# A change to a kernel

A Trainium2 kernel in raw Bass. Each change is traced through the code before it is run; then its result is given, and at the end why.

## The inputs

From the reference program:

~~~python
D_MODEL = 1024
BATCH = 1
SEQ = 256
DEPTH = 1
N_HEADS_ATTN = 8
HEAD_DIM = 64
ATTN_WIDTH = N_HEADS_ATTN * HEAD_DIM
IDX_HEADS = 8
IDX_DIM = 32
TOPK_MAX = 256
Q_BLOCK = 128
CONV_WIDTH = D_MODEL - ATTN_WIDTH
CONV_GROUPS = 8
CONV_K = 3
MIX_WIDTH = ATTN_WIDTH + CONV_WIDTH
ROPE_THETA = 500000.0
ROPE_DIM = HEAD_DIM // 4
D_FF = ((-(-8 * D_MODEL // 3)) + 255) // 256 * 256
DEEPNORM_ALPHA = (2.0 * DEPTH) ** 0.25
DEEPNORM_BETA = (8.0 * DEPTH) ** -0.25
EPS = 1e-5
NEG_INF = -1e30
IN_SPLITS = (ATTN_WIDTH, HEAD_DIM, HEAD_DIM, IDX_HEADS * IDX_DIM, IDX_DIM, IDX_HEADS,
             CONV_WIDTH, CONV_WIDTH, CONV_WIDTH)
IN_COLS = sum(IN_SPLITS)
DEPTH_2 = 2
N_MIXERS = 4
N_PER_MIXER = tuple((DEPTH_2 - m + N_MIXERS - 1) // N_MIXERS for m in range(N_MIXERS))
PLE_DIM = 256
ROPE_THETA_2 = 10000.0
EPS_2 = 1e-6
D_FF_2 = (-((-8 * D_MODEL) // 3) + 255) // 256 * 256
GLA_HEADS = 4
GLA_DK = D_MODEL // 2
GLA_DV = D_MODEL
GLA_HK = GLA_DK // GLA_HEADS
def setup_inputs(seed=0):
    out = dict(first_inputs(seed))
    for name, value in second_inputs(seed + 1).items():
        if name != "x":
            out[name + "_2"] = value
    return out
def setup_inputs(seed=0):
    import zlib
    import numpy as np
    out = dict(_drawn_inputs(seed))
    spreads = {}
    factors = {'ple_norm_2': 5.684,
     'gla_b_gate_f_2': 8.0,
     'gla_b_gate_b_2': 8.0,
     'diff_g_q_2': 3.644,
     'diff_g_k_2': 3.703,
     'diff_lam_q1_2': 2.864,
     'diff_lam_k1_2': 5.567,
     'diff_lam_k2_2': 6.176,
     'diff_g_sub_2': 2.796}
    for name, (base, spread) in spreads.items():
        noise = np.random.default_rng([zlib.crc32(name.encode()), seed]).standard_normal(out[name].shape)
        drawn = base * np.exp(spread * noise) if base else spread * noise
        out[name] = jnp.asarray(drawn.astype(out[name].dtype))
    for name, factor in factors.items():
        out[name] = (out[name] * factor).astype(out[name].dtype)
    return out
~~~

## The kernel

This version passes the check below. Parts that the changes do not touch are left out, as marked.

~~~python
from contextlib import ExitStack
import numpy as np
import concourse.bass as bass
from concourse import mybir
F32 = mybir.dt.float32
F32R = mybir.dt.float32r
ALU = mybir.AluOpType
ACT = mybir.ActivationFunctionType
AX = mybir.AxisListType.X
P = 128
T = 256
D = 1024
KT = D // P
# ... lines 14 to 21 left out
EPS1, EPS2 = 1e-5, 1e-6
GH, GDK, GDV = 4, 128, 256
# ... lines 24 to 38 left out
    at, n = {}, 0
    for name, k in rows:
        at[name] = n
# ... lines 42 to 76 left out
    def __init__(self, name, n, cols, tiles, dmas, by="split", loop=False, ahead=True, ring=True,
                 slot=None):
        self.name, self.n, self.cols, self.tiles, self.dmas = name, n, cols, tiles, dmas
# ... lines 80 to 119 left out
        ph.next = next((q for q in phases[n + 1:] if q.split), None) if ph.ahead else None
# ... lines 121 to 123 left out
class At:
# ... lines 125 to 132 left out
    def lin(self, base, per):
        return base + self.i * per if self.it is None else self.it * (2 * per) + (base + (1 + self.b) * per)
# ... lines 135 to 146 left out
def wait(eng, sem, value):
    if not isinstance(value, int) or value > 0:
        eng.wait_ge(sem, value)
class Steps:
    def __init__(self, eng, own):
        self.eng, self.own, self.n = eng, own, {}
    def seen(self, sem, k=1):
        self.n[sem.name] = self.n.get(sem.name, 0) + k
    def next(self, sem, k=1):
        self.seen(sem, k)
        self.eng.wait_ge(sem, self.n[sem.name])
    def again(self, sem=None, less=0):
        sem = sem or self.own
        wait(self.eng, sem, self.n.get(sem.name, 0) - less)
    def did(self, ins, sem=None):
        sem = sem or self.own
        self.seen(sem)
        ins.then_inc(sem, 1)
    def link(self, ins, sem=None):
        self.did(ins, sem)
        self.again(sem)
class Banks:
# ... lines 169 to 173 left out
    def claim(self, b, sem):
        self.settle(b)
        self.n[sem.name] = self.n.get(sem.name, 0) + 1
        self.last[b.name] = (sem, self.n[sem.name])
        return self.n[sem.name]
# ... lines 179 to 181 left out
def build(nc, a, out):
    ctx = ExitStack()
    with ctx:
# ... lines 185 to 188 left out
        place = {}
        def sb(name, words, dt=F32, at=None):
            o = taken[0] if at is None else at
            if at is None:
                taken[0] += (words + 7) // 8 * 8
            assert o + words <= ARENA, (name, o + words)
            place[name] = o
            return nc.alloc_sbuf_tensor_at(name, [P, words], dt, offset=BASE + 4 * o)
# ... lines 197 to 200 left out
        ones = sb("ones", P)
# ... lines 202 to 215 left out
        res = sb("res", KT * T)
# ... lines 217 to 219 left out
        mean = sb("mean", T)
        sq_sum = sb("sq_sum", T)
        rstd = sb("rstd", T + 2)
        work = sb("work", 2048)
        acthi, actlo = sb("acthi", FT * T, F32R), sb("actlo", FT * T, F32R)
        U = place["acthi"]
        xin, pin = sb("xin", 2048, at=place["work"]), sb("pin", 1024, at=U + 9600)
# ... lines 227 to 232 stand in the diff
        upad = sb("upad", 4 * (T + 2), at=U + 5376)
        conv = sb("conv", 4 * T, at=U + 6408)
        mixed = sb("mixed", KT * T, at=U + 7432)
        relu = sb("relu", 2 * 384, at=U + 9480)
        score, kept = sb("score", 384, at=U + 10248), sb("kept", 384, at=U + 10632)
        mix_sq = sb("mix_sq", KT * T, at=U)
        W = place["work"]
# ... lines 240 to 246 left out
        xlo = sb("xlo", KT * T, F32R, at=place["om"])
# ... lines 248 to 256 left out
        g_sq = sb("g_sq", 2048, at=place["olo"])
        g_rs = sb("g_rs", 1024, at=U + 8192)
        O = place["om"]
# ... lines 260 to 262 left out
        g_z = sb("g_z", T, at=place["mean"])
# ... lines 264 to 269 left out
        o_tok = sb("o_tok", 2048, at=O)
        G = [ctx.enter_context(nc.psum_tensor(f"gemm{i}", [P, 512], F32)) for i in range(4)]
        X = [ctx.enter_context(nc.psum_tensor(f"aux{i}", [P, 512], F32)) for i in range(4)]
        def sem(name):
            return ctx.enter_context(nc.semaphore(name))
        landed = [sem("landed0"), sem("landed1")]
        side_in = sem("side_in")
        late_scaled, sq_added = sem("late_scaled"), sem("sq_added")
        res_in, mod_set = sem("res_in"), sem("mod_set")
        c_in, early_in = sem("c_in"), [sem("early_in0"), sem("early_in1")]
        params_in, gates_in, const_in, x_in = sem("params_in"), sem("gates_in"), sem("const_in"), sem("x_in")
        set_zero = sem("set_zero")
        hi_ready, lo_ready = sem("hi_ready"), sem("lo_ready")
        scaled_by_c, pool_summed, dve_summed = sem("scaled_by_c"), sem("pool_summed"), sem("dve_summed")
        z_done = sem("z_done")
        tile_done = sem("tile_done")
        dve_read = sem("dve_read")
        act_step, dve_step, pool_step = sem("act_step"), sem("dve_step"), sem("pool_step")
        setup_t, c_ready_t, c_ready, p_in = sem("setup_t"), sem("c_ready_t"), sem("c_ready"), sem("p_in")
        lam_sum, lam_exp = sem("lam_sum"), sem("lam_exp")
# ... lines 290 to 297 stand in the diff
            sem("v_src"), sem("gc_ready"), sem("idx_done"), sem("relu_done"), sem("idx_acc"))
        mixed_ready, mod_done, mod_read = sem("mixed_ready"), sem("mod_done"), sem("mod_read")
        score_done, score_read, max_ready, exp_done, prob_ready = (
            sem("score_done"), sem("score_read"), sem("max_ready"), sem("exp_done"), sem("prob_ready"))
        trans_done, pt_ready, pv_done, pv_read = sem("trans_done"), sem("pt_ready"), sem("pv_done"), sem("pv_read")
# ... lines 303 to 326 left out
        def tl(buf, t, n=1, w=T):
            if isinstance(t, int):
                return buf[:, t * w:(t + n) * w]
            return buf[:, bass.ds(t * w, n * w)]
        def bc(ap, n):
            w = ap.shape[1]
            return ap.rearrange("p (r n) -> p r n", r=1).to_broadcast([P, n, w])
        def v3(ap, n):
            return ap.rearrange("p (r n) -> p r n", r=n)
# ... lines 336 to 357 left out
        def down(w):
# ... lines 359 to 373 left out
        sources = {
# ... lines 375 to 377 left out
            "out0": columns(a["w_out"][0], 0),
            "gate_up0": gate_up(a["w_gate"][0], 0, a["w_up"][0], 0), "down0": down(a["w_down"][0]),
            "gla_z": z_slab,
# ... lines 381 to 385 left out
        for k in (1, 2):
            f_in, w_p = a["ffn_w_in_2"][k - 1], a["ple_w_proj_2"][k - 1]
            sources[f"gate_up{k}"] = gate_up(f_in, 0, f_in, F)
            sources[f"down{k}"] = down(a["ffn_w_out_2"][k - 1])
            sources[f"ple_proj{k}"] = lambda i, slot, w_p=w_p: [(flat(slot, 2, D), kmaj(w_p, 0, D))]
            sources[f"ple_gate{k}"] = columns(a["ple_w_gate_2"][k - 1], 0)
        def bank_of(ph, at, t):
            if ph.tiles == 2:
                return (G[t], 72) if ph.name == "in_v" else (G[2 * at.parity + t], 512)
            if ph.tiles == 8:
                return (G + X[1:])[t % 7], T
            return G[at.parity if ph.tiles == 1 else t], T
        def quarters(ph, t):
            early = {1: (4,), 2: (2, 2), 4: (1, 1, 1, 1) if ph.name[:3] == "in_" else (2, 2, 0, 0), 8: (4,) + 7 * (0,)}
            each = early[ph.tiles]
            return range(sum(each[:t]), sum(each[:t + 1]))
        def follow(ph, at):
            if at.it is not None:
                return ph, At(at.i + 1, at.it, at.b + 1)
# ... lines 405 to 410 stand in the diff
        def _(sp):
            sp.dma_start(rows_c[0:KT, :], a["c"][0].rearrange("(r n) -> r n", n=P)).then_inc(c_in, 16)
            sp.dma_start(ident, a["shape_constants"][:, 0:P]).then_inc(c_in, 16)
            for ph in PHASES:
                if ph.by == "pool":
                    continue
                if not ph.ring:
# ... lines 418 to 420 left out
                    for dst, src in sources[ph.name](0, early[i]):
                        sp.dma_start(dst, src).then_inc(early_in[i], 16)
                    if i == 1:
                        sp.dma_start(v3(xin[:, :], 2), a["x"][0].rearrange("(t p) n -> p t n", p=P)).then_inc(x_in, 16)
# ... lines 425 to 435 left out
            for tt in range(TT):
                sp.wait_ge(out_read, 2 * (tt + 1))
                sp.dma_start(out[0, tt * P:(tt + 1) * P, :], tl(o_tok, tt, w=D)).then_inc(stored, 16)
            sp.wait_ge(stored, 16 * TT)
        @block.gpsimd
        def _(pool):
            me = Steps(pool, pool_step)
            me.did(pool.memset(ones[:, :], 1.0), set_zero)
            me.did(pool.memset(eps[:, 0:1], EPS1), set_zero)
            me.did(pool.memset(eps[:, 1:2], EPS2), set_zero)
            def rope_cosines(r):
                src, tiles, cos = ((2, (0, 1), "cos_q"), (4, (2, 3), "cos_q"), (8, (4, 7), None), (8, (5, 6), "cos_i"))[r]
# ... lines 448 to 450 left out
                if cos:
                    me.did(pool.tensor_tensor(v3(tl(rope_out, tiles[0], 2), 2), v3(tl(rope_in, tiles[0], 2), 2),
                                              bc(C(cos, T), 2), ALU.mult), rope_cos)
# ... lines 454 to 458 left out
            for t in range(KT):
                me.did(pool.tensor_scalar(tl(om, t), tl(res, t), mod[:, 8 + t:9 + t], mod[:, t:t + 1],
                                          ALU.mult, ALU.add), om_ready)
# ... lines 462 to 464 left out
            def sum_slab(i):
# ... lines 466 to 468 left out
                me.link(pool.tensor_tensor(w[:, 0:2048], w[:, 0:2048], w[:, 2048:4096], ALU.add))
                me.link(pool.tensor_tensor(w[:, 0:1024], w[:, 0:1024], w[:, 1024:2048], ALU.add))
                wait(pool, mod_done, half_free(i))
                pool.wait_ge(olo_ready, KT)
                me.did(pool.tensor_tensor(tl(macc, mod_half(i), w=512), w[:, 0:512], w[:, 512:1024], ALU.add), pool_summed)
# ... lines 474 to 486 left out
            def ffn(k):
                ph = PH[f"gate_up{k}"]
                n0 = FT * k
                def body(at):
                    for j in range(2):
                        n = at.lin(n0 + j, 2)
                        t = at.lin(j, 2)
                        wait(pool, silu_done, n + 1)
                        wait(pool, up_in, n + 1)
                        wait(pool, actlo_ready, n - 1)
                        pool.tensor_tensor(tl(prod, j), tl(sg, j), tl(ut, j), ALU.mult).then_inc(prod_done, 1)
                        if not (isinstance(t, int) and t == 0):
                            wait(pool, acthi_ready, n)
                            pool.tensor_tensor(tl(actlo, t - 1), tl(prod, 1 - j), tl(acthi, t - 1).bitcast(F32),
                                               ALU.subtract).then_inc(actlo_ready, 1)
                rounds(pool, ph, body)
# ... lines 503 to 509 stand in the diff
                me.next(sq_ready, 2)
                me.did(pool.tensor_tensor(sq_sum[:, :], tl(sq, 0), tl(sq, 1), ALU.add))
                for t in range(2, KT):
                    me.next(sq_ready)
                    me.again()
                    ins = pool.tensor_tensor(sq_sum[:, :], sq_sum[:, :], tl(sq, t), ALU.add)
                    me.did(ins) if t < KT - 1 else me.did(ins, squares_summed)
            def add_square(m, a0, slots, parity, n=None):
                wait(pool, sq_added, m + a0)
                src = tl(slots, parity)
                if isinstance(m, int) and m == 0:
                    pool.tensor_copy(sq_sum[:, :], src).then_inc(sq_added, 1)
                else:
                    last = isinstance(m, int) and m == KT - 1
                    pool.tensor_tensor(sq_sum[:, :], sq_sum[:, :], src, ALU.add).then_inc(
                        squares_summed if last else sq_added, 1)
            def sum_squares_early(name):
                n, a0, ph = me.n.get(sq_ready.name, 0), me.n.get(sq_added.name, 0), PH[name]
                def body(at):
                    for t in range(ph.tiles):
                        m = at.lin(t, ph.tiles)
                        pool.wait_ge(sq_ready, m + (n + 1))
                        add_square(m, a0, dsq, t % 2 if ph.tiles > 1 else at.parity)
                rounds(pool, ph, body)
                me.seen(sq_ready, KT)
                me.seen(sq_added, KT - 1)
                me.seen(squares_summed)
            def ple(k):
                a0 = me.n.get(sq_added.name, 0)
                for t in range(KT):
# ... lines 540 to 545 left out
                    if k == 1:
                        for m in {KT - 1: (t - 2, t - 1, t)}.get(t, (t - 2,) if t >= 2 else ()):
                            me.next(sq_ready)
                            add_square(m, a0, gsq, m % 2)
                if k == 1:
                    me.seen(sq_added, KT - 1)
                    me.seen(squares_summed)
            def late_tiles(n):
                pool.wait_ge(sd_ready, (5, 6)[n])
                for t in (4, 6):
                    me.did(pool.tensor_tensor(v3(tl(res, t, 2), 2), v3(tl(res, t, 2), 2), bc(rstd[:, 0:T], 2),
                                              ALU.mult), late_scaled)
            late_tiles(0)
            ffn(0)
            late_tiles(1)
            skip_squares("gla_z")
            sum_squares()
            pool.wait_ge(z_ready, 1)
            for d in range(2):
                me.link(pool.memset(seg[d][:, :], 1.0))
                edge = 0 if d == 0 else CH - 1
                me.did(pool.memset(v3(seg[d][:, :], 16)[:, :, edge:edge + 1], 0.0), seg_ready)
# ... lines 568 to 570 left out
            for h in range(GH):
# ... lines 572 to 574 left out
            skip_squares("gate_up1")
# ... lines 576 to 579 left out
            for r in range(8):
# ... lines 581 to 584 left out
                me.did(pool.tensor_tensor(v3(d_t1[:, :], 2), v3(tl(buf, t, 2), 2), bc(C("cos_d", T), 2),
                                          ALU.mult), qk_cos)
            skip_squares("gate_up2")
# ... lines 588 to 592 left out
        def _(act):
# ... lines 594 to 609 left out
            for n, bank in enumerate((X[0], X[1], X[2], G[1])):
                me.next(setup_t)
                me.did(act.activation(tl(res, n, w=512), bank[:, :], ACT.Copy), res_in)
# ... lines 613 to 623 left out
            def ahead(ph, at, q):
# ... lines 625 to 627 left out
                if q == 0:
                    wait(act, tile_done, at.lin(ph.tile0, ph.tiles))
                split(*nxt, q)
            def high_and_square(m, o, a0, src, hi, slots, parity):
                wait(act, om_ready, m + (o + 1))
                act.activation(tl(hi, m), src, ACT.Copy).then_inc(ohi_ready, 1)
                wait(act, sq_added, m + (a0 - 1))
                act.activation(tl(slots, parity), tl(res, m), ACT.Square).then_inc(sq_ready, 1)
            def next_seen():
                for sem_ in (om_ready, ohi_ready, sq_ready):
                    me.seen(sem_, KT)
                me.seen(sq_added, KT - 1)
            def prep(order=range(KT), free=None, squares=False, then=None, hi=ohi):
                if free:
                    wait(act, tile_done, free)
                for t in order:
# ... lines 644 to 647 left out
                    if squares:
                        me.did(act.activation(tl(sq, t), tl(res, t), ACT.Square), sq_ready)
            def root(bank, n, scale, e, dst, done=stat_done, ready=sd_ready):
                me.next(done)
                me.link(act.activation(dst, bank[:, 0:n], ACT.Ln, bias=eps[:, e:e + 1], scale=scale))
                me.did(act.activation(dst, dst, ACT.Exp, scale=-0.5), ready)
            def roots(pairs, scale, e, done=stat_done, ready=sd_ready):
                for bank, dst in pairs:
                    me.next(done)
                    me.did(act.activation(dst, bank[:, :], ACT.Ln, bias=eps[:, e:e + 1], scale=scale))
                me.again()
                for bank, dst in pairs:
                    me.did(act.activation(dst, dst, ACT.Exp, scale=-0.5), ready)
            def squares(groups, src, buf):
                for g in groups:
                    me.next(mixed_ready, 2)
                    me.did(act.activation(tl(buf, 2 * g, 2), tl(src, 2 * g, 2), ACT.Square), sq_ready)
            def group_root(groups, src, buf, scale, e, banks, then=None):
# ... lines 666 to 668 left out
                roots([(banks[n], tl(buf, 2 * g, 2)) for n, g in enumerate(groups)], scale, e)
            act.wait_ge(set_zero, 3)
            for q in range(4):
                split(PH["in_q"], At(0), q)
            act.wait_ge(mod_set, 1)
            me.again(res_in)
            for t in range(KT):
# ... lines 676 to 681 stand in the diff
                    bank, n = bank_of(ph, at, t)
                    kw = {"scale": scale_of(t)} if scale_of else {}
                    me.did(act.activation(dst_of(at, t), bank[:, 0:n], ACT.Copy, **kw), sem_)
                return one
            def gemm(name, one=None, after=None):
                ph = PH[name]
                def body(at):
                    for t in range(ph.tiles):
                        for q in quarters(ph, t):
                            ahead(ph, at, q)
                        if one:
                            one(ph, at, t)
                        if after:
                            after(at, t)
                rounds(act, ph, body)
            def scale_by_c(i):
                ph = PH[f"ada{i}"]
                act.wait_ge(side_in, 16 * (POOL_SLABS.index(i) + 1))
                for k in range(KT):
                    w = raw[ph.slot][:, 512 * k:512 * (k + 1)]
                    ins = act.activation(w, w, ACT.Copy, scale=c_act[:, k:k + 1])
# ... lines 703 to 705 left out
            me.did(act.activation(lam[:, 2:4], lam[:, 0:2], ACT.Exp), lam_exp)
# ... lines 707 to 720 left out
            for i in range(NH + 1):
                if i < NH:
                    me.next(max_ready)
                    for qt, (c0, n) in enumerate(((0, P), (P, 2 * P))):
                        ap = logit[:, 384 * (i % 2) + c0:384 * (i % 2) + c0 + n]
                        ins = act.activation(ap, ap, ACT.Exp, bias=neg_max[:, 2 * (i % 2) + qt:2 * (i % 2) + qt + 1],
# ... lines 727 to 735 left out
                    if i >= 3:
                        act.wait_ge(pv_done, i - 2)
                    me.did(act.activation(tl(prob_t, (i - 1) % 2, w=384), G[2 + (i - 1) % 2][:, 0:384],
                                          ACT.Copy), pt_ready)
# ... lines 740 to 751 stand in the diff
                    if t < KT:
                        me.did(act.activation(tl(res, t), tl(res, t), ACT.Identity, bias=b[:, t:t + 1],
                                              scale=g[:, t:t + 1]), res_ready)
                    if squares and t:
                        me.again(res_ready, less=int(t < KT))
                        me.did(act.activation(tl(sq, t - 1), tl(res, t - 1), ACT.Square), sq_ready)
            def ffn(k):
                n0 = FT * k
                def high(n, t, j):
                    wait(act, prod_done, n + 1)
                    act.activation(tl(acthi, t), tl(prod, j), ACT.Copy).then_inc(acthi_ready, 1)
                def after(at, t):
                    if t % 2 == 0:
                        return
                    j = t // 2
                    n, m = at.lin(n0 + j, 2), at.lin(j, 2)
                    wait(act, gate_in, n + 1)
                    wait(act, prod_done, n - 1)
                    act.activation(tl(sg, j), tl(gt, j), ACT.Silu).then_inc(silu_done, 1)
                    if not (isinstance(m, int) and m == 0):
                        high(n - 1, m - 1, 1 - j)
                gemm(f"gate_up{k}", after=after)
# ... lines 774 to 780 stand in the diff
            ffn(0)
            layer_norm(1, True)
            root(X[0], T + 2, 1.0 / D, 1, rstd[:, :])
            def out_gemm(name):
                o, a0 = me.n.get(om_ready.name, 0), me.n.get(sq_added.name, 0)
                gemm(name, after=lambda at, t: high_and_square(4 * at.i + t, o, a0, tl(om_next, t % 2), ohi, dsq, t % 2))
# ... lines 787 to 789 left out
            for d in range(2):
                act.wait_ge(la_read, 2 * d + 2)
                me.link(act.activation(g_b[d][:, :], g_la[d][:, :], ACT.Abs))
                me.link(act.activation(g_b[d][:, :], g_b[d][:, :], ACT.Exp, scale=-1.0))
                me.did(act.activation(g_b[d][:, :], g_b[d][:, :], ACT.Ln, bias=ones[:, 0:1]), lg_ready)
            def v_dst(buf):
                return lambda at, t: buf[:, t * D + at.i * 512:t * D + at.i * 512 + 512]
            v_scale = lambda t: rstd[:, T + t:T + t + 1]
# ... lines 798 to 800 left out
            def gla_after(at, t):
                if at.i == 1 and t == 0:
                    for d in range(2):
                        me.next(b_ready)
                        me.did(act.activation(g_la[d][:, :], g_b[d][:, :], ACT.Exp, scale=1.0 / TAU), grow_ready)
                        me.did(act.activation(g_ke[d][:, :], g_b[d][:, :], ACT.Exp, scale=-1.0 / TAU), grow_ready)
                if at.i == 1 and t == 1:
                    for d in range(2):
                        me.next(dist_ready)
                        me.did(act.activation(g_b[d][:, :], g_b[d][:, :], ACT.Exp, scale=1.0 / TAU), fall_ready)
# ... lines 811 to 815 left out
            for h in range(GH + 1):
                if h < GH:
                    me.next(kt_done)
                    me.did(act.activation(kd_tok[:, :], G[1][:, :], ACT.Copy), kt_ready)
                if h == 0:
                    wait(act, tile_done, PH["gla_r"].tile0 + 8)
                else:
                    act.wait_ge(go_read, h)
                    me.did(act.activation(tl(g_sq, 2 * h - 2, 2), tl(g_o, 2 * h - 2, 2), ACT.Square), sq_ready)
# ... lines 825 to 827 left out
            def ple(k):
                gemm(f"ple_proj{k}", evac(lambda at, t: tl(pp, t), pp_ready))
                root(X[0], T, 1.0 / D, 1, rstd[:, 0:T])
                def after(at, t):
                    n = KT * (k - 1) + 4 * at.i + t
                    act.wait_ge(ple_in, n + 1)
                    wait(act, ple_prod, n - 1)
                    act.activation(tl(sg, t % 2), tl(gt, t % 2), ACT.Sigmoid).then_inc(ple_sig, 1)
                    m = 4 * at.i + t
                    if early and m:
                        high_and_square(m - 1, o, a0, tl(om, m - 1), dhi, gsq, (m - 1) % 2)
                o, a0 = me.n.get(om_ready.name, 0), me.n.get(sq_added.name, 0)
                early = k == 1
                gemm(f"ple_gate{k}", after=after)
                if early:
                    high_and_square(KT - 1, o, a0, tl(om, KT - 1), dhi, gsq, 1)
                    next_seen()
            root(X[0], T, 1.0 / D, 1, rstd[:, 0:T])
            ffn(1)
            ple(1)
            root(X[0], T + 2, 1.0 / D, 1, rstd[:, :])
            for base, name in ((0, "diff_q"), (4, "diff_k")):
                def after(at, t, base=base):
                    buf = d_q if base == 0 else d_k
                    if t % 2 == 1:
                        r = base + 2 * at.i + t // 2
                        act.wait_ge(qk_src, 2 * r + 2)
                        if r >= 2:
                            act.wait_ge(qk_stat, r - 1)
                        me.did(act.activation(tl(d_sq, r % 2, w=512), tl(buf, 2 * (r - base), 2), ACT.Square), qk_sq)
                    if t == 3:
                        r = base + 2 * at.i
                        if r >= 2:
                            act.wait_ge(qk_normed, r)
                        roots([(X[n], tl(d_rs, n, w=512)) for n in range(2)], 1.0 / HD, 1, qk_stat, qk_sd)
                gemm(name, after=after)
            gemm("diff_v", evac(v_dst(d_v), v_ready, v_scale))
            for i in range(NH + 1):
                if i < NH:
                    me.next(max_ready)
                    for c in range(2):
                        for qt in range(2):
# ... lines 870 to 872 left out
                            ins = act.activation(tl(d_p, 4 * (i % 2) + 2 * c + qt),
                                                 G[2 * (i % 2) + c][:, qt * T:(qt + 1) * T], ACT.Exp,
                                                 bias=neg_max[:, n:n + 1], scale=HD ** -0.5,
# ... lines 876 to 892 left out
        def _(dve):
            me = Steps(dve, dve_step)
            def low(ph, at, q):
                slot, w = (ph.slot + at.parity) % 2, ph.cols // 4
                hslot = (ph.j0 + at.parity) % 2
                dve.wait_ge(hi_ready, at.lin(4 * ph.j0 + q + 1, 4))
                dve.tensor_tensor(wlo[hslot][:, q * w:(q + 1) * w], raw[slot][:, q * w:(q + 1) * w],
                                  whi[hslot][:, q * w:(q + 1) * w].bitcast(F32), ALU.subtract).then_inc(lo_ready, 1)
            def gemm(name, one=None, after=None):
                ph = PH[name]
                def body(at):
                    for t in range(ph.tiles):
                        nxt = follow(ph, at)
                        if nxt is not None:
                            for q in quarters(ph, t):
                                low(*nxt, q)
                        if one:
                            wait(dve, tile_done, at.lin(ph.tile0 + t + 1, ph.tiles))
                            one(at, t, bank_of(ph, at, t)[0])
                        if after:
                            after(at, t)
                rounds(dve, ph, body)
            def low_part(m, src, hi, lo):
                return dve.tensor_tensor(tl(lo, m), src, tl(hi, m).bitcast(F32), ALU.subtract)
            def prep(make, order=range(KT), free=None, hi=ohi, lo=olo):
                if free:
                    wait(dve, tile_done, free)
# ... lines 920 to 929 left out
            def modulate(i):
# ... lines 931 to 937 left out
                wait(dve, mod_done, half_free(i))
# ... lines 939 to 1011 left out
            for h in range(IH):
                me.next(relu_done)
                for tt, c0, n in BLOCKS:
                    w = vtok[:, 72 * tt + 64 + h:72 * tt + 65 + h]
                    r = relu[:, 384 * (h % 2) + c0:384 * (h % 2) + c0 + n]
                    if h:
                        me.again(idx_acc, less=1)
                        me.did(dve.scalar_tensor_tensor(score[:, c0:c0 + n], r, w, score[:, c0:c0 + n],
                                                        ALU.mult, ALU.add), idx_acc)
                    else:
                        me.did(dve.tensor_scalar(score[:, c0:c0 + n], r, w, None, ALU.mult), idx_acc)
            def short_conv(at, t, bank):
                u = upad[:, (T + 2) * t:(T + 2) * (t + 1)]
                me.next(gc_ready)
                me.link(dve.tensor_tensor(u[:, 2:T + 2], bank[:, 0:T], tl(gc, t), ALU.mult), dve_read)
                me.link(dve.tensor_scalar(tl(conv, t), u[:, 0:T], A("conv_w", t), None, ALU.mult))
                for j in (1, 2):
                    me.link(dve.scalar_tensor_tensor(tl(conv, t), u[:, j:j + T], A("conv_w", 4 * j + t), tl(conv, t),
                                                     ALU.mult, ALU.add))
            gemm("in_hc", short_conv)
            me.again(idx_acc)
            me.link(dve.tensor_tensor(kept[:, :], score[:, :], C("causal", 384), ALU.add))
# ... lines 1034 to 1041 left out
            me.link(dve.tensor_scalar(allow[:, :], kept[:, :], TAKEN / 1e3, NEG, ALU.is_gt, ALU.mult))
            me.did(dve.tensor_tensor(allow[:, :], allow[:, :], C("causal", 384), ALU.add))
# ... lines 1044 to 1046 left out
            def group_make(src, buf, gain):
                def make(t):
                    if t % 2 == 0:
                        me.next(sd_ready)
# ... lines 1051 to 1055 left out
            for i in range(NH + 3):
                if i < NH:
# ... lines 1058 to 1061 left out
                    me.link(dve.scalar_tensor_tensor(lg, G[i % 2][:, 0:384], HD ** -0.5, allow[:, :],
                                                     ALU.mult, ALU.add), score_read)
# ... lines 1064 to 1069 left out
                if 1 <= i <= NH:
                    me.next(exp_done)
                    s = (i - 1) % 2
                    me.link(dve.reciprocal(rsum[:, 2 * s:2 * s + 2], sums[:, 2 * s:2 * s + 2]))
# ... lines 1074 to 1083 left out
            me.link(dve.tensor_tensor(mod[:, 16:48], X[3][:, 16:48], A("b_ada", 16, 32), ALU.add), mod_read)
            me.link(dve.tensor_scalar(mod[:, 32:40], mod[:, 32:40], 1.0, None, ALU.add))
            me.did(dve.tensor_tensor(fold[:, 0:8], A("ln1_g", 0, 8), mod[:, 32:40], ALU.mult))
            me.link(dve.tensor_tensor(fold[:, 8:16], A("ln1_b", 0, 8), mod[:, 32:40], ALU.mult))
            me.did(dve.tensor_tensor(fold[:, 8:16], fold[:, 8:16], mod[:, 24:32], ALU.add))
# ... lines 1089 to 1091 left out
            me.link(dve.tensor_tensor(fold[:, 40:48], A("ln2_b", 0, 8), B("norm_mix_2", 0, 8), ALU.mult))
            for q in range(4):
                low(PH["out0"], At(0), q)
            me.again(mixed_ready)
            prep(mix_make, order=(0, 1, 2, 3))
            def residual(tiles, gate=None):
                def one(at, t, bank):
                    m = at.lin(t, tiles)
                    if gate is None:
                        ins = dve.tensor_tensor(tl(res, m), bank[:, 0:T], tl(res, m), ALU.add)
                    else:
                        g = mod[:, gate + m:gate + m + 1] if isinstance(m, int) else mod[:, bass.ds(m + gate, 1)]
                        ins = dve.scalar_tensor_tensor(tl(res, m), bank[:, 0:T], g, tl(res, m), ALU.mult, ALU.add)
                    ins.then_inc(dve_read, 1)
                return one
            def add_to_residual(name, gate=None, after=None):
                gemm(name, residual(PH[name].tiles, gate), after)
                me.seen(dve_read, PH[name].tiles * PH[name].n)
            add_to_residual("out0", 16)
            def layer_norm(n):
# ... lines 1112 to 1117 stand in the diff
                me.next(sd_ready)
                me.again(centered)
                def scaled_tiles(t):
                    if t in (0, 2):
                        me.link(dve.tensor_tensor(v3(tl(res, t, 2), 2), v3(tl(res, t, 2), 2), bc(rstd[:, 0:T], 2),
                                                  ALU.mult))
                    elif t in (4, 6):
                        me.next(late_scaled)
                g, b = (fold[:, 0:8], fold[:, 8:16]) if n == 0 else (fold[:, 32:40], fold[:, 40:48])
                def make(t):
                    scaled_tiles(t)
                    return dve.tensor_scalar(tl(om, t), tl(res, t), g[:, t:t + 1], b[:, t:t + 1], ALU.mult, ALU.add)
                prep(make, free=PH["out0" if n == 0 else "down0"].tile0 + 8)
            def root():
                me.next(sd_ready)
            def out_gemm(name, row):
                d, l = me.n.get(dve_read.name, 0), me.n.get(olo_ready.name, 0)
# ... lines 1135 to 1137 left out
                def after(at, t):
                    m = 4 * at.i + t
                    dve.wait_ge(dve_read, d + m + 1)
                    wait(dve, olo_ready, l + m - 1)
                    me.did(dve.tensor_scalar(tl(om_next, m % 2), tl(res, m), B("norm_ffn_2", row + m), None, ALU.mult),
                           om_ready)
                    if m:
                        rest(m - 1)
                add_to_residual(name, None, after)
                rest(KT - 1)
            def ffn(k):
                n0 = FT * k
                def one(at, t, bank):
                    j = t // 2
                    n = at.lin(n0 + j, 2)
                    wait(dve, silu_done if t % 2 == 0 else prod_done, n - 1)
# ... lines 1154 to 1156 left out
                    else:
                        ins = dve.tensor_tensor(dst, bank[:, 0:T], rstd[:, 0:T], ALU.mult)
                    ins.then_inc(gate_in if t % 2 == 0 else up_in, 1)
                gemm(f"gate_up{k}", one)
                if k == 0:
                    dve.wait_ge(res_ready, KT)
                d, h = me.n.get(dve_read.name, 0), me.n.get(ohi_ready.name, 0)
                def early(at, t):
# ... lines 1165 to 1167 left out
                    dve.wait_ge(dve_read, at.lin(d + 1, 1))
                    dve.tensor_scalar(tl(om, m), tl(res, m), gain, None, ALU.mult).then_inc(om_ready, 1)
                    dve.wait_ge(ohi_ready, at.lin(h + 1, 1))
                    dve.tensor_tensor(tl(olo, m), tl(om, m), tl(ohi, m).bitcast(F32), ALU.subtract).then_inc(olo_ready, 1)
                add_to_residual(f"down{k}", 40 if k == 0 else None, early if k else None)
# ... lines 1173 to 1175 left out
            def ple(k):
                gemm(f"ple_proj{k}")
                root()
# ... lines 1179 to 1181 left out
                def add(t):
                    me.next(ple_prod)
                    ins = dve.tensor_tensor(tl(res, t), tl(res, t), tl(prod, t % 2), ALU.add)
# ... lines 1185 to 1187 left out
                    me.link(ins, ple_added)
                    me.did(dve.tensor_scalar(tl(om, t), tl(res, t), B("norm_mix_2", KT + t), None, ALU.mult), om_ready)
# ... lines 1190 to 1193 left out
                def one(at, t, bank):
                    m = 4 * at.i + t
                    wait(dve, ple_sig, KT * (k - 1) + m - 1)
                    me.did(dve.tensor_tensor(tl(gt, t % 2), bank[:, 0:T], rstd[:, 0:T], ALU.mult), ple_in)
                    if m:
                        add(m - 1)
                gemm(f"ple_gate{k}", one)
                add(KT - 1)
# ... lines 1202 to 1204 left out
            root()
            me.next(z_done)
            for o in (0, 32):
                ins = dve.tensor_tensor(g_z[o:o + RANK, :], X[1][o:o + RANK, 0:T], rstd[o:o + RANK, 0:T], ALU.mult)
            me.did(ins, z_ready)
            def scaled(buf, ready, k=None):
                def one(at, t, bank):
                    m = 4 * at.i + t
                    if k is None:
                        ins = dve.tensor_tensor(tl(buf, m), bank[:, 0:T], rstd[:, 0:T], ALU.mult)
                    else:
                        ins = dve.scalar_tensor_tensor(tl(buf, m), bank[:, 0:T], k, rstd[:, 0:T], ALU.mult, ALU.mult)
                    me.did(ins, ready)
                return one
            gemm("gla_q", scaled(g_q, dve_read, GDK ** -0.5))
# ... lines 1220 to 1287 left out
            dve.wait_ge(res_ready, 2 * KT)
# ... lines 1289 to 1308 left out
            for base, name in ((0, "diff_q"), (4, "diff_k")):
                def after(at, t, base=base):
                    r = base + 2 * at.i
                    if t == 1 and r:
                        turn(r - 2)
                    if t == 3:
                        if r:
                            turn(r - 1)
                        normalize(r)
                        normalize(r + 1)
# ... lines 1319 to 1357 left out
        def _(pe):
# ... lines 1359 to 1369 left out
            def gemm(name, freed, shape="plain", olo_from=None, order=range(KT), after=None, before=None,
# ... lines 1371 to 1373 left out
                def body(at):
# ... lines 1375 to 1378 left out
                    pe.wait_ge(lo_ready, at.lin(4 * (ph.j0 + 1), 4))
                    first = isinstance(at.i, int) and at.i == 0
                    for t in range(ph.tiles):
                        bank, n = bank_of(ph, at, t)
                        if shape == "gate_up":
# ... lines 1384 to 1386 left out
                            else:
                                wait(pe, by, at.lin(FT * int(name[-1]) + t // 2 - 1, 2))
                        elif shape == "down" and not first:
                            wait(pe, freed, at.lin(base - 1, 1))
# ... lines 1391 to 1425 left out
            def stats(tok=False):
# ... lines 1427 to 1433 left out
                ins.then_inc(stat_done, 1)
            def group_stats(groups, mat, buf, ready_banks):
                for n, g in enumerate(groups):
# ... lines 1437 to 1439 left out
                    pe.matmul(bank[:, :], mat, tl(buf, 2 * g, 2), start=True, stop=True).then_inc(stat_done, 1)
# ... lines 1441 to 1452 left out
            banks.claim(X[3], mod_read)
            pe.wait_ge(params_in, 16 * (len(ROWS_A) + len(ROWS_B) + 4))
            banks.claim(G[0], dve_read)
# ... lines 1456 to 1460 left out
            for n, bank in enumerate((X[0], X[1], X[2], G[1])):
                banks.claim(bank, res_in)
                for k in range(2):
                    for tt in range(TT):
                        ins = pe.transpose(bank[:, k * T + tt * P:k * T + (tt + 1) * P],
                                           tl(xin, tt, w=D)[:, (2 * n + k) * P:(2 * n + k + 1) * P], ident)
                ins.then_inc(setup_t, 1)
            modulation(3)
            banks.claim(X[3], mod_read)
# ... lines 1470 to 1472 left out
            for layer in range(2):
                bank = X[1 + layer]
                banks.claim(bank, dve_read)
# ... lines 1476 to 1481 left out
            def rotate(r):
                bank = X[(0, 1, 2, 0)[r]]
                banks.claim(bank, rot_read)
# ... lines 1485 to 1500 left out
            for h in range(IH):
                banks.claim(G[h % 4], relu_done)
# ... lines 1503 to 1507 left out
            gemm("in_hc", dve_read)
# ... lines 1509 to 1511 left out
            def scores(i):
                banks.claim(G[i % 2], score_read)
# ... lines 1514 to 1519 left out
            for i in range(NH + 2):
# ... lines 1521 to 1524 left out
                if 1 <= i <= NH:
                    bank, lg = G[2 + (i - 1) % 2], tl(logit, (i - 1) % 2, w=384)
                    banks.claim(bank, pt_ready)
# ... lines 1528 to 1531 left out
                if i >= 2:
                    h = i - 2
                    bank, pt = X[h // 2 % 2], tl(prob_t, h % 2, w=384)
                    if h % 2 == 0:
                        banks.claim(bank, mixed_ready)
# ... lines 1537 to 1541 left out
                              skip_group_check=True).then_inc(pv_done, 1)
            def next_operand():
                OPERANDS[0] += KT
                return OPERANDS[0]
            def mean_sums(tiles):
# ... lines 1547 to 1564 stand in the diff
            gemm("out0", dve_read, olo_from=8, order=(4, 5, 6, 7, 0, 1, 2, 3),
                 after=lambda at, t: mean_sums([4 * at.i + t - 1]) if 4 * at.i + t else None)
            def ffn(k, stat):
                def after(at, t):
                    if stat and t == 0 and at.it is None and at.i == 0:
                        stats()
                gemm(f"gate_up{k}", gate_in, shape="gate_up", olo_from=next_operand(), after=after)
                STREAM[0] = banks.n[dve_read.name]
# ... lines 1573 to 1575 left out
                gemm(f"down{k}", dve_read, shape="down", before=before,
                     after=lambda at, t: mean_sums([KT - 2]) if k == 0 and at.it is None and at.i == KT - 1 else None)
# ... lines 1578 to 1586 left out
            ph = PH["gla_z"]
            slot = ph.slot
            pe.wait_ge(landed[slot], ph.landed[0])
            banks.claim(X[1], z_ready)
# ... lines 1591 to 1595 left out
            gemm("gla_q", dve_read, after=lambda at, t: stats(tok=True) if t == 0 else None)
            pe.wait_ge(z_ready, 1)
            pe.wait_ge(gates_in, 32)
            for b in range(4):
                banks.claim(X[b], la_read)
# ... lines 1601 to 1606 left out
            gemm("gla_k", dve_read)
# ... lines 1608 to 1612 left out
            def outputs(h):
                bank = X[2 + h % 2]
                banks.claim(bank, go_read)
                pe.wait_ge(st_ready, h + 1)
                first = True
                for e in range(2):
                    for tt in range(TT):
                        v = g_v[:, tt * D + h * GDV + e * P:tt * D + h * GDV + e * P + P]
# ... lines 1621 to 1634 left out
            for h in range(GH + 1):
                if h < GH:
                    banks.claim(G[0], gs_read)
# ... lines 1638 to 1643 left out
                    banks.claim(G[1], kt_ready)
# ... lines 1645 to 1651 left out
                if h < GH:
                    pe.wait_ge(kt_ready, h + 1)
                    for bank in (X[1], X[0], G[2], G[3]):
                        banks.claim(bank, u_read)
# ... lines 1656 to 1663 left out
            for h in range(GH):
# ... lines 1665 to 1670 left out
                if h % 2:
                    ins.then_inc(stat_done, 1)
# ... lines 1673 to 1686 left out
            for base, name in ((0, "diff_q"), (4, "diff_k")):
                def after(at, t, base=base):
                    r = base + 2 * at.i
                    if r == 0 and t == 0:
                        stats(tok=True)
                    if t == 1 and r:
                        partners(r - 2)
                    if t == 3:
                        if r:
                            partners(r - 1)
                        block_sums(r)
                        block_sums(r + 1)
# ... lines 1699 to 1764 left out
~~~

## The check

Each version is built for the chip and then run in the instruction-level simulator with its race detector on. The run must end, and the outputs must be finite and agree with the reference within bounds. A version can fail by a data race, a semaphore race, a deadlock, NaN or inf, wrong values, a read of memory that it has not written, or a refusal by the build. The simulator fills memory that was never written with NaN and refuses most reads of bytes that still belong to an earlier tile.

## Change 1, to the kernel above

~~~diff
--- before.py
+++ after.py
@@ -227,6 +227,7 @@
         rows_a, rows_b, rows_c = (sb(f"rows_{n}", P, at=U + 1024 + P * i) for i, n in enumerate("abc"))
         early = [sb(f"early{i}", SLAB, at=U + 1408 + SLAB * i) for i in range(2)]
         sq, pp = sb("sq", 2048, at=U), sb("pp", 2048, at=U + 4096)
+        ln_sq = sb("ln_sq", 2048, at=place["work"])
         rope_in, rope_out = sb("rope_in", 2048, at=U), sb("rope_out", 2048, at=U + 2048)
         vtok = sb("vtok", 2 * 72, at=U + 4096)
         gc = sb("gc", 4 * T, at=U + 4352)
@@ -290,8 +291,9 @@
         om_ready, ohi_ready, olo_ready = sem("om_ready"), sem("ohi_ready"), sem("olo_ready")
         sq_ready, stat_done, sd_ready = sem("sq_ready"), sem("stat_done"), sem("sd_ready")
         squares_summed = sem("squares_summed")
-        mean_done, mean_ready, centered, normed, res_ready = (
-            sem("mean_done"), sem("mean_ready"), sem("centered"), sem("normed"), sem("res_ready"))
+        mean_done, mean_ready, mean_sq, centered, res_ready = (
+            sem("mean_done"), sem("mean_ready"), sem("mean_sq"), sem("centered"), sem("res_ready"))
+        ln_sq_ready, var_ready = sem("ln_sq_ready"), sem("var_ready")
         rope_src, rope_cos, rot_done, rot_read, roped = (
             sem("rope_src"), sem("rope_cos"), sem("rot_done"), sem("rot_read"), sem("roped"))
         v_src, gc_ready, idx_done, relu_done, idx_acc = (
@@ -405,6 +407,7 @@
             if at.i + 1 < ph.n:
                 return ph, At(at.i + 1)
             return (ph.next, At(0)) if ph.next else None
+        FIRST_RES = {"out0": 7, "down0": 7 + KT}
         reader_done = {"split": lo_ready, "dve": dve_summed, "pool": pool_summed, "pe": z_done}
         block = ctx.enter_context(nc.Block())
         @block.sync
@@ -503,7 +506,7 @@
                 wait(pool, acthi_ready, n0 + FT)
                 pool.tensor_tensor(tl(actlo, FT - 1), tl(prod, 1), tl(acthi, FT - 1).bitcast(F32),
                                    ALU.subtract).then_inc(actlo_ready, 1)
-            SQ_BEFORE = {"gla_z": 4 + 4 + 4, "gate_up1": GH, "gate_up2": 4}
+            SQ_BEFORE = {"gla_z": 4, "gate_up1": GH, "gate_up2": 4}
             def skip_squares(name):
                 me.seen(sq_ready, SQ_BEFORE[name])
             def sum_squares():
@@ -676,6 +679,12 @@
                 me.did(act.activation(tl(ohi, t), tl(res, t), ACT.Identity, bias=mod[:, t:t + 1],
                                       scale=mod[:, 8 + t:9 + t]), ohi_ready)
                 me.seen(om_ready)
+            def tile_square(freed):
+                def after(at, t, tiles):
+                    m = at.lin(t, tiles)
+                    wait(act, dve_read, m + (freed + 1))
+                    act.activation(tl(ln_sq, m), tl(res, m), ACT.Square, scale=D ** -0.5).then_inc(ln_sq_ready, 1)
+                return after
             def evac(dst_of, sem_, scale_of=None):
                 def one(ph, at, t):
                     wait(act, tile_done, at.lin(ph.tile0 + t + 1, ph.tiles))
@@ -740,12 +749,14 @@
             group_root((0, 1), mixed, mix_sq, 1.0 / HD, 0, X[0:2],
                        lambda: [split(PH["out0"], At(0), q) for q in range(4)])
             prep(order=(0, 1, 2, 3))
-            gemm("out0")
+            square0 = tile_square(FIRST_RES["out0"])
+            gemm("out0", after=lambda at, t: square0(at, t, 4))
             def layer_norm(n, squares):
-                for t in range(0, KT, 2):
-                    me.next(centered)
-                    me.did(act.activation(tl(sq, t, 2), tl(res, t, 2), ACT.Square), sq_ready)
-                root(X[1], T, 1.0 / D, 0, rstd[:, 0:T])
+                me.next(mean_done)
+                me.did(act.activation(sq_sum[:, :], X[0][:, 0:T], ACT.Square, scale=1.0 / D), mean_sq)
+                me.next(var_ready)
+                me.link(act.activation(rstd[:, 0:T], rstd[:, 0:T], ACT.Ln))
+                me.did(act.activation(rstd[:, 0:T], rstd[:, 0:T], ACT.Exp, scale=-0.5), sd_ready)
                 g, b = (fold[:, 16:24], fold[:, 24:32]) if n == 0 else (A("ln2_g", 0, 8), A("ln2_b", 0, 8))
                 prep(free=PH["out0" if n == 0 else "down0"].tile0 + 8)
                 for t in range(KT + 1):
@@ -774,7 +785,8 @@
                 high(n0 + FT - 1, FT - 1, 1)
                 o, a0 = me.n.get(om_ready.name, 0), me.n.get(sq_added.name, 0)
                 early = lambda at, t: high_and_square(at.i, o, a0, tl(om, at.i), ohi, dsq, at.parity)
-                gemm(f"down{k}", after=early if k else None)
+                square0 = tile_square(FIRST_RES["down0"])
+                gemm(f"down{k}", after=early if k else lambda at, t: square0(at, t, 1))
                 if k:
                     next_seen()
             layer_norm(0, False)
@@ -1112,6 +1124,9 @@
                 me.again(dve_read)
                 me.next(mean_done)
                 me.link(dve.tensor_scalar(mean[:, :], X[0][:, 0:T], 1.0 / D, None, ALU.mult), mean_ready)
+                me.next(mean_sq)
+                me.link(dve.tensor_tensor(rstd[:, 0:T], X[1][:, 0:T], sq_sum[:, :], ALU.subtract))
+                me.link(dve.tensor_scalar(rstd[:, 0:T], rstd[:, 0:T], 0.0, EPS1, ALU.max, ALU.add), var_ready)
                 for t in range(0, KT, 2):
                     me.did(dve.tensor_tensor(v3(tl(res, t, 2), 2), v3(tl(res, t, 2), 2), bc(mean[:, :], 2),
                                              ALU.subtract), centered)
@@ -1547,18 +1562,15 @@
                 for t in tiles:
                     if t == 0:
                         banks.claim(X[0], mean_ready)
+                        banks.claim(X[1], sd_ready)
                     pe.wait_ge(dve_read, STREAM[0] + t + 1)
-                    ins = pe.matmul(X[0][:, 0:T], ones[:, :], tl(res, t), start=(t == 0), stop=(t == KT - 1))
+                    pe.matmul(X[0][:, 0:T], ones[:, :], tl(res, t), start=(t == 0), stop=(t == KT - 1))
+                    me.next(ln_sq_ready)
+                    ins = pe.matmul(X[1][:, 0:T], ones[:, :], tl(ln_sq, t), start=(t == 0), stop=(t == KT - 1))
                     if t == KT - 1:
                         ins.then_inc(mean_done, 1)
             def layer_norm():
                 mean_sums(range(KT - 1, KT))
-                banks.claim(X[1], sd_ready)
-                for t in range(KT):
-                    if t % 2 == 0:
-                        me.next(sq_ready)
-                    ins = pe.matmul(X[1][:, 0:T], ones[:, :], tl(sq, t), start=(t == 0), stop=(t == KT - 1))
-                ins.then_inc(stat_done, 1)
             group_stats((0, 1), C("blk"), mix_sq, X[0:2])
             OPERANDS = [8]
             STREAM = [banks.n[dve_read.name]]
~~~

### Trace

1. Hunks in order.
- `ln_sq`: 2048 words at `place["work"]`, an alias of `work`/`xin`; no growth.
- Semaphores: `normed` goes; `mean_sq`, `ln_sq_ready`, `var_ready` come.
- `FIRST_RES = {"out0": 7, "down0": 7 + KT}`: thresholds on `dve_read`.
- Pool: `SQ_BEFORE["gla_z"]` goes from 12 to 4.
- ACT: `tile_square` reads `res` tile m, writes `ln_sq` tile m, increments `ln_sq_ready`.
- ACT: `gemm("out0")` gets that callback. `layer_norm` loses its four `centered` waits, its squares and `root`; it gains a Square of X[0] into `sq_sum`, then Ln and Exp on `rstd` with `sd_ready`.
- ACT: `down0` gets the callback with one tile per slab.
- DVE: waits `mean_sq`, writes `rstd` from X[1] and `sq_sum`, increments `var_ready`, and then centres `res`.
- PE: `mean_sums` also claims X[1] and sums `ln_sq` tiles there; the `sq_ready`/`stat_done` loop goes.

2. Are the `dve_read` thresholds right? Printed claims on `dve_read` before out0 are G[0] (1), two layers (2) and the four `in_hc` tiles, 7 in all. Tile m=0 of out0 waits for 8, m=3 for 11, m=7 for 15. PE waits for `STREAM[0] + t + 1` with the same base. out0 adds 8, and gate_up0 increments `gate_in`/`up_in`, so down0 starts at 15: m=0 waits 16, m=7 waits 23. This agrees as far as printed.

3. Do the `ln_sq` writes hit live data? Some users of `work` are in lines left out. In down0, ACT waits until DVE has read the down tile; PE needed the activations for that tile, so the final `prod` reads precede it. In out0 the same chain goes back through `mixed_ready`. The later writers of the area follow `mean_done`, through `sd_ready` or `om_ready`. No fault appears in the printed lines.

4. Can the ACT wait deadlock? At out0 tile m ACT first issues its `ahead` quarters and then waits for DVE's tile m. DVE's `low` needs just those quarters, then `tile_done`. PE sums tile m-1 after the matmuls of tile m, and ACT squares m-1 without needing tile m. For m=0, 4 and 7 each dependency goes backwards. The `before` callback of down0 is left out, so its order is not judged. No cycle is shown.

5. Do the counts of removed increments agree? ACT no longer gives 4 `sq_ready` per norm; PE no longer takes 4, and Pool skips only the 4 of the mixed groups. `stat_done` loses one increment and one wait per norm. `sd_ready` still gets one per norm: 4 groups, then 5 and 6, equal to Pool's `(5, 6)[n]`. The values close; what each value now implies needs step 8.

6. Is the arithmetic sound? Square with `scale=D ** -0.5` gives x²/D, so X[1] is E[x²]. Square of X[0] with 1/D gives mean². The difference is clamped at 0 and gets EPS1, then Ln and Exp(-0.5) give rstd. Operands are legal: DVE takes one PSUM input, X[1], and `sq_sum` from SBUF. X[1] is claimed until `sd_ready`, which follows DVE's read.

7. Is X[0] read safely? ACT reads it after `me.next(mean_done)`, and DVE computes `mean` from it after the same semaphore. Nothing orders the two reads. The Trainium skill, in "PSUM — Partial Sum Buffer", counts ScalarE and VectorE reads of one bank and quadrant at the same time as a collision, read against read included. That is a possible conflict; whether it is reported for two reads is less clear than for a write.

8. The removed block held ACT's wait `me.next(centered)`, four times. Who relied on it? Before the change, `sd_ready` followed the squares of all four pairs, so `sd_ready` at 5 implied that all centring was complete. Pool uses exactly that: `pool.wait_ge(sd_ready, (5, 6)[n])`, then for t in (4, 6) `pool.tensor_tensor(v3(tl(res, t, 2), 2), ..., bc(rstd[:, 0:T], 2), ALU.mult)` in place.

9. The new order for norm 0:
- DVE issues the `rstd` ops; the second increments `var_ready`.
- DVE then starts centring t=0, 2, 4, 6, each `res -= mean` over 512 columns, with `centered`.
- ACT meanwhile waits only for `var_ready`, runs Ln and Exp over 256 columns, and raises `sd_ready` to 5.
- Pool passes and reads and writes `res` tiles 4,5 and then 6,7.
Does anything order Pool after DVE's subtraction of tiles 4 to 7? `late_tiles(0)` has a wait on `sd_ready` alone, and no printed line has ACT wait for `centered` before `sd_ready`. DVE's `me.again(centered)` holds only DVE. So DVE's read-modify-write and Pool's read-modify-write of the same bytes are unordered.

10. Could `late_scaled` close it? It is incremented by Pool after its multiply and awaited by DVE later in `make`; it orders the following DVE scaling, not the centring. Could Pool's earlier program help? Its waits before `late_tiles(0)` belong to work before out0's norm. The question stays open in the code, so the race is real. `late_tiles(1)` with value 6 repeats it.

11. Other readers: DVE's own scaling of tiles 0 to 3 follows `me.again(centered)`. ACT's affine on `res` comes after `prep`, whose lines are partly left out. `sq_sum` is written by ACT and read by DVE before `var_ready`, and Pool's next write follows `sd_ready`; that is ordered.

12. Ranking: the unordered DVE subtraction and Pool multiplication of `res` tiles 4 to 7 exist in the dependency graph on every schedule. If Pool came first the value would also be wrong, but a race detector reports the pair first. The X[0] double read would land in the same class. The forecast is a data race in the first layer norm.

Verdict before the run: it fails with a data race (chance of passing: 4 in 100).

### Result

The version failed with a data race.

~~~text
PsumBankConflict: PSUM bank conflict (core 0): Activation READ(aux0) and the earlier DVE READ(aux0) both use PSUM bank 4, partitions 0-31, and nothing orders them: the earlier instruction is DVE instruction #283 and engine Activation is only synchronized with DVE instructions through #282.
Prior Instruction I-3422 : DVE TensorScalarPtr wait:S[mean_done]>=1 out=[dt.float32@mean_78_set:[[256, 128], [1, 256]]] in=[dt.float32@aux0_set:[[512, 128], [1, 256]], 0.0009765625] op0=AluOpType.mult reverse0=False op1=AluOpType.bypass reverse1=False apply_transpose=False is_tensor_scalar_addr=False is_scalar_tensor_tensor=False is_tensor_tensor_scan=False negate_second_output=False  update:S[mean_ready]++1
Current Instruction I-1509 : ACT Activation wait:S[mean_done]>=1 out=[dt.float32@sq_sum_79_set:[[256, 128], [1, 256]]] in=[dt.float32@aux0_set:[[512, 128], [1, 256]], 0, 0.0009765625, 0] func=ActivationFunctionType.Square  update:S[mean_sq]++1
~~~

## Trying a fix

Step 7 found it: on `mean_done`, DVE #283 (I-3422) and ACT I-1509 both read aux0, which is X[0]. ACT needs `mean_ready`, and X[0]'s claim its new last reader, `mean_sq`. Steps 8 to 10 hold too: Pool must count four `centered` per norm.

~~~diff
--- before.py
+++ after.py
@@ -556,4 +556,5 @@
             def late_tiles(n):
                 pool.wait_ge(sd_ready, (5, 6)[n])
+                me.next(centered, KT // 2)
                 for t in (4, 6):
                     me.did(pool.tensor_tensor(v3(tl(res, t, 2), 2), v3(tl(res, t, 2), 2), bc(rstd[:, 0:T], 2),
@@ -753,5 +754,5 @@
             gemm("out0", after=lambda at, t: square0(at, t, 4))
             def layer_norm(n, squares):
-                me.next(mean_done)
+                me.next(mean_ready)
                 me.did(act.activation(sq_sum[:, :], X[0][:, 0:T], ACT.Square, scale=1.0 / D), mean_sq)
                 me.next(var_ready)
@@ -1562,5 +1563,5 @@
                 for t in tiles:
                     if t == 0:
-                        banks.claim(X[0], mean_ready)
+                        banks.claim(X[0], mean_sq)
                         banks.claim(X[1], sd_ready)
                     pe.wait_ge(dve_read, STREAM[0] + t + 1)
~~~

ACT's Square now follows DVE's `mean`, and DVE raises `mean_ready` before it waits for `mean_sq`, so no cycle arises. Pool waits for 4, then 8, `centered`, matching DVE's four subtractions per norm, which need nothing from Pool's late scaling. Each norm gives one `mean_sq`, so the claim counts agree. The remaining risk is a hidden fault over `ln_sq` in the second norm, where aliases and the `before` callback stand in left-out lines. Chance of passing: 85 in 100.

The patched version passed the check.

The run confirms the three hunks together in the simulator, and the patched version was not run on a chip. None was tested alone, so the run does not show the new X[0] claim or Pool's wait to be needed. Both orders cure the hazards. Given up: ACT's Square beside DVE's `mean`, and Pool scaling tiles 4 and 5 after the third `centered`. "need nothing from Pool's late scaling" holds within one norm: the second follows the first's `late_scaled`.

## Why change 1 failed

The PSUM page decides: two engines in one bank and quadrant need an order, reads included; its chip runs had ScalarE-read with VectorE-read raise `PSUM_COLLISION` and mostly return wrong data. This kernel on a chip is not run. Before the change only DVE read the layer norm's sums in X[0]. For `res`, an in-place update must follow the last writer; ACT's four `centered` waits ahead of `sd_ready` supplied that.

The trace in hindsight. Step 7 found the reported pair, but the verdict ranked another cause first.
Step 12 is false in "a race detector reports the pair first": the reads of X[0] follow `mean_done`, which comes before `var_ready` and `sd_ready` and so before Pool's access.
Step 7 is false in "whether it is reported for two reads is less clear": the PSUM page says read-read collisions raised the error on 20/20 executes, and the message reports one.
The race on `res` tiles 4 to 7 in steps 8 to 10 follows from the printed code; no run reached it unpatched, and the patched version orders it by Pool's wait on `centered`.
Steps 2, 3 and 4 rested partly on left-out lines. The pass supports the thresholds and the `ln_sq` alias in the simulator only.

To carry over. When a change gives a second engine an access to a PSUM bank and 32-partition quadrant, check that something orders it with the first engine's accesses, reads included, since a shared wait on the producer does not order two readers. When a wait is removed ahead of an increment, check who used that increment as proof of the waited-for work.
